# A change to a kernel

A Trainium2 kernel in raw Bass. Each change is traced through the code before it is run; then its result is given, and at the end why.

## The inputs

From the reference program:

~~~python
D_MODEL = 1024
BATCH = 1
SEQ = 512
DEPTH = 2
DEC_BATCH = 8
DEC_SEQ = 16
PAST_LEN = 512
CHUNK = 64
Q_BLOCK = 128
MIX_DIM = D_MODEL
D_FF = 2816
FFN_RES = 0.5
EPS = 1e-6
MLA_HEADS = 8
MLA_NOPE = 64
MLA_ROPE = 32
MLA_V = 64
MLA_Q_LORA = 256
MLA_KV_LORA = 128
ROPE_THETA = 10000.0
MLA_SCALE = (MLA_NOPE + MLA_ROPE) ** -0.5
ML_HEADS = 4
ML_DK = 64
ML_DV = 64
ML_CONV = 4
HG_HEADS = 4
HG_DK = 64
HG_DV = 64
SPLIT_SIZES = (MLA_Q_LORA, MLA_KV_LORA, MLA_ROPE,
               2 * ML_HEADS * ML_DK, ML_HEADS * ML_DV, ML_HEADS * ML_DV, ML_HEADS, ML_HEADS,
               HG_HEADS * HG_DK, HG_HEADS * HG_DK, HG_HEADS * HG_DV, HG_HEADS * HG_DV)
IN_DIM = sum(SPLIT_SIZES)
kernel_name = 'hybrid_stream_mla_mlstm_hgrn2_step'
~~~

The reference program's inputs, by name, type and shape:

~~~text
x_prompt: float32 [1, 512, 1024]
x_sample: float32 [8, 16, 1024]
cache_ckv: float32 [2, 8, 512, 128]
cache_kpe: float32 [2, 8, 512, 32]
state_mlstm_c: float32 [2, 8, 4, 64, 64]
state_mlstm_n: float32 [2, 8, 4, 64]
state_mlstm_m: float32 [2, 8, 4]
state_mlstm_conv: float32 [2, 8, 3, 512]
state_hgrn: float32 [2, 8, 4, 64, 64]
ln_gains: float32 [2, 6, 1024]
w_ffn_in: float32 [2, 2, 1024, 5632]
w_ffn_out: float32 [2, 2, 2816, 1024]
w_in: float32 [2, 1024, 2472]
w_out: float32 [2, 1024, 1024]
mla_q_norm: float32 [2, 256]
mla_kv_norm: float32 [2, 128]
mla_w_uq: float32 [2, 256, 768]
mla_w_uk: float32 [2, 128, 8, 64]
mla_w_uv: float32 [2, 128, 8, 64]
ml_conv_w: float32 [2, 4, 512]
ml_conv_b: float32 [2, 512]
ml_gate_bias: float32 [2, 2, 4]
hg_lb_raw: float32 [2, 256]
hg_norm: float32 [2, 64]
~~~

## The kernel

This version passes the check below. Parts that the changes do not touch are left out, as marked.

~~~python
from contextlib import ExitStack
import numpy as np
import concourse.bass as bass
from concourse import mybir
F32 = mybir.dt.float32
F32R = mybir.dt.float32r
U8 = mybir.dt.uint8
ACT = mybir.ActivationFunctionType
ALU = mybir.AluOpType
AX_X = mybir.AxisListType.X
P = 128
LAYERS, D, DFF = 2, 1024, 2816
TP, NSEQ, TS = 512, 8, 16
T = TP + NSEQ * TS
HALF = T // 2
KD = D // P
TILES = T // P
# ... lines 18 to 24 stand in the diff
MH, DK = 4, 64
AUG = DK + 1
EPS = 1e-6
FAR = 1e30
PARTS = (4, 6, 6, 6)
HT, HMAX = sum(PARTS), max(PARTS)
DOWN = KD
PART_AT = [sum(PARTS[:p]) + p * DOWN for p in range(len(PARTS))]
# ... lines 33 to 88 left out
def shape_constants():
    inv = (10000.0 ** (-np.arange(0, ROPE, 2, dtype=np.float32) / ROPE)).astype(np.float32)
    pos = np.concatenate([np.arange(TP), np.tile(PAST + np.arange(TS), NSEQ)]).astype(np.float32)
# ... lines 92 to 117 left out
    owner = (np.arange(P)[:, None] // TS == np.arange(NSEQ)[None, :]).astype(np.float32)
# ... lines 119 to 122 left out
    def __init__(self, sem, per_layer, credit=0):
        self.sem, self.per_layer, self.credit = sem, per_layer, credit
    def nth(self, l, k):
        return self.sem, l * self.per_layer + (k + 1 + self.credit)
class Step:
    def __init__(self, event, k):
        self.event, self.sem, self.k = event, event.sem, k
    def nth(self, l, k):
        return self.event.nth(l, self.k + k)
class Chain:
    def __init__(self, eng, sem):
        self.eng, self.sem, self.n = eng, sem, 0
# ... lines 135 to 138 left out
def encoder(nc, A, O):
    ctx = ExitStack()
    ctx.enter_context(nc.allow_non_contiguous_dma(reason="single columns of small states and biases"))
    def tile(stack, name, shape, dt=F32):
        return stack.enter_context(nc.sbuf_tensor(name, shape, dt))
    def sem(name):
        return ctx.enter_context(nc.semaphore(name))
    def steps(name, n):
        whole = event(name, n)
        return [Step(whole, k) for k in range(n)]
    def event(name, per_layer, credit=0):
        return Event(sem(name), per_layer, credit)
    X = tile(ctx, "x", [P, KD, T])
    Y = tile(ctx, "y", [P, KD, T])
    s_w = ExitStack()
# ... lines 154 to 156 left out
    s_w.close()
    QKC = tile(ctx, "qkc", [P, 4, T])
    G3 = tile(ctx, "g3", [P, T])
    s_w = ExitStack()
    GOING = tile(s_w, "going", [MH, T])
    s_w.close()
# ... lines 163 to 170 left out
    s_w = ExitStack()
# ... lines 172 to 174 left out
    s_w.close()
    s_w = ExitStack()
# ... lines 177 to 179 left out
    s_w.close()
    DD0 = tile(ctx, "dd0", [P, 2, T])
    QK0 = tile(ctx, "qk0", [P, 2, T])
    DD1 = tile(ctx, "dd1", [P, 2, T])
    LVL = tile(ctx, "lvl", [P, NLEV, P], U8)
# ... lines 185 to 190 stand in the diff
    IDENT = tile(ctx, "ident", [P, P])
    ONES = tile(ctx, "ones", [P, P])
# ... lines 193 to 199 left out
    PS = ctx.enter_context(nc.psum_tensor("ps", [P, 8, 512], F32))
    SY, SX = UB[:, 0, :], UB[:, 1, :]
    END_X, END_Y = (0, 6, 0, 6, 0), (4, 6, 0, 4, 6)
    psf = PS[:, :, :].rearrange("p b n -> p (b n)")
    s_io = ExitStack()
    XIO = tile(s_io, "xio", [P, TILES, D])
    s_yg = ExitStack()
    YG = tile(s_yg, "yg", [P, KD, T])
    s_yg.close()
    s_io.close()
    s_xn = ExitStack()
    XH = tile(s_xn, "xh", [P, KD, T], F32R)
    XL = tile(s_xn, "xl", [P, KD, T], F32R)
    s_in = ExitStack()
# ... lines 214 to 217 left out
    s_in.close()
    s_h = ExitStack()
    tile(s_h, "gap_t4", [P, HMAX * T + PARTS[0] * T])
    T4 = tile(s_h, "t4", [P, QUARTERS, HALF])
    s_h.close()
    s_h = ExitStack()
# ... lines 224 to 226 left out
    s_h.close()
    s_h = ExitStack()
# ... lines 229 to 232 left out
    s_h.close()
    s_hg, s_vo, s_ml, s_mla = ExitStack(), ExitStack(), ExitStack(), ExitStack()
    HI = tile(s_hg, "hi", [P, TILES, MH, DK])
    HGG = tile(s_hg, "hgg", [P, TILES, MH, DK])
    s_im = ExitStack()
    CSS = tile(s_im, "css", [P, 2, NSEQ, 2 * AUG])
    CST = tile(s_im, "cst", [P, 2, 2 * AUG])
    s_im.close()
# ... lines 241 to 245 left out
    EXTS = tile(s_ml, "exts", [P, 4, NSEQ, TS + 3])
# ... lines 247 to 249 left out
    KPER = tile(s_mla, "kper", [P, T])
    WUQ = tile(s_mla, "wuq", [P, 2, H, P])
    WUK = tile(s_mla, "wuk", [P, H, NOPE])
    WUV = tile(s_mla, "wuv", [P, H * 64])
    s_mla.close()
# ... lines 255 to 264 left out
    s_ml.close()
    s_ho = ExitStack()
# ... lines 267 to 270 left out
    s_ho.close()
    s_ho = ExitStack()
    WRAW3 = tile(s_ho, "wraw3", [P, KD, 256])[:, :, :]
    s_ho.close()
    s_vo.close()
    s_hg.close()
# ... lines 277 to 283 stand in the diff
    QT = tile(s_p, "qt", [P, 2, T])
    KT = tile(s_p, "kt", [P, 2, TP])
    VM = tile(s_p, "vm", [P, PT_, H * 64])
    PB = tile(s_p, "pb", [P, 2, TP])
# ... lines 288 to 306 stand in the diff
    QG = tile(s_w, "qg", [P, 2, T])
    DARG = tile(s_w, "darg", [P, MH, P])
# ... lines 309 to 318 left out
    QM2 = tile(s_w, "qm2", [P, 2, 2, P])
    s_w.close()
# ... lines 321 to 328 stand in the diff
    PTA = ATB[:, AT_HALF:2 * AT_HALF, :]
    BC, KK = HF, Y[:, 6:8, :]
# ... lines 331 to 354 left out
    xc_act, xc_dve = event("xc_act", 2 * n_x), event("xc_dve", 2 * n_x)
    h_ready, ss_sb = event("h_ready", n_s + 2), event("ss_sb", 4 * n_s)
# ... lines 357 to 369 stand in the diff
    ql_ps, ql_sb = event("ql_ps", H), event("ql_sb", H)
    NT = H * PT_
    s_ps, nm_sb, exp_sb = event("s_ps", NT), event("nm_sb", NT), event("exp_sb", NT)
    t_ps, pt_sb = event("t_ps", NT), event("pt_sb", NT)
# ... lines 374 to 380 stand in the diff
    spv_ps, ol_sb = event("spv_ps", NSEQ), event("ol_sb", NSEQ)
    uo_ps, mla_done = event("uo_ps", 1), event("mla_done", 1)
# ... lines 383 to 389 left out
    ga_sb, gl_sb, ge_sb, gt_sb = steps("gates_act", 4)
    gab_sb, gd_sb = steps("gates_dve", 2)
# ... lines 392 to 395 left out
        event(n, TILES) for n in ("nb_ps", "mk_ps", "wexp_sb", "wt_sb", "kw_sb"))
# ... lines 397 to 401 left out
    za_sb, zs_sb, zd_sb, bc_sb = steps("hgrn_dve", 4)
    zl_sb, zk_sb, ze_sb = steps("hgrn_act", 3)
# ... lines 404 to 408 left out
        event(n, TILES) for n in ("kdt_sb", "ho_ps", "hsq_sb", "hrs_sb", "hr_sb", "oo_sb"))
# ... lines 410 to 479 left out
    def _(sp):
        def load(u, b, pieces, hold=False, behind=2):
            sp.wait_ge(lo_ready, u - behind + 3)
            if hold:
                held(sp)
            for dst, src in pieces:
                sp.dma_start(dst, src).then_inc(loaded[b], LOAD_INC // len(pieces))
# ... lines 487 to 525 left out
        def mixers(l):
# ... lines 527 to 534 left out
            sp.wait_ge(*tok_sb.nth(l, 0))
            bring(hg_in, DROP, A["c_drop"])
            sp.wait_ge(*qk_ps.nth(l, 2 * H - 1))
# ... lines 538 to 571 left out
        sp.dma_start(IDENT[:, :], A["c_ident"]).then_inc(x_in, 16)
# ... lines 573 to 589 left out
    def _(pe):
# ... lines 591 to 869 left out
        def mla_prep(l):
# ... lines 871 to 882 left out
            mm.then_inc(wukt_ps.sem, 1)
            for t in range(TILES):
                mm = pe.transpose(psf[:, 5 * 512 + t * P:5 * 512 + (t + 1) * P], CKVT[:, t * P:(t + 1) * P], IDENT[:, :])
            mm.then_inc(tok_ps.sem, 1)
            for t in range(PT_):
                if t == 0:
                    pe.wait_ge(*wukt_sb.nth(l, 0))
                if t == 2:
                    pe.wait_ge(*tok_sb.nth(l, 0))
# ... lines 892 to 930 left out
        def head_queries(l, h, half):
            if h:
                pe.wait_ge(*q_ready.nth(l, 2 * (h - 1) + half))
                pe.wait_ge(*qk_sb.nth(l, 2 * (h - 1) + half))
                if half:
                    pe.wait_ge(*ql_sb.nth(l, h - 1))
# ... lines 937 to 947 left out
        def head_latents(l, h):
            pe.wait_ge(*qk_sb.nth(l, 2 * h + 1))
            pe.wait_ge(*q_ready.nth(l, 2 * h + 1))
            if h:
                pe.wait_ge(*ql_sb.nth(l, h - 1))
            pe.matmul(PS[:, 2, 0:P], WUKT[:, h, :], QT[0:NOPE, h % 2, TP:T], start=True, stop=True)
            pe.matmul(PS[0:ROPE, 1, HALF:HALF + P], PAIR, QT[NOPE:P, h % 2, TP:T], start=True, stop=True)\
# ... lines 955 to 967 left out
        def attend_transpose(l, n):
# ... lines 969 to 972 left out
            for k in range(i + 1):
                mm = pe.transpose(PS[:, 5, k * P:(k + 1) * P], PB[:, n % 2, k * P:(k + 1) * P], IDENT[:, :])
# ... lines 975 to 986 left out
        def pair_rows(l, pair):
            pe.wait_ge(*rs_sb.nth(l, pair))
            pe.wait_ge(*kt_sb.nth(l, min(2 * pair + 3, H - 1)))
            for i in range(PT_):
                for e in range(2):
                    mm = pe.matmul(PS[64 * e:64 * e + 64, 7, i * P:(i + 1) * P], RS[:, i, e:e + 1].broadcast_to([P, 64]),
                                   IDENT[:, :], start=True, stop=True)
            mm.then_inc(rb_ps.sem, 1)
        def gate_columns(l):
            pe.wait_ge(*ge_sb.nth(l, 0))
            pe.wait_ge(ml_in, 16 + (l + 1) * 64)
            pe.wait_ge(*ql_sb.nth(l, H - 1))
            pe.wait_ge(*q_ready.nth(l, 2 * H - 1))
            pe.wait_ge(*qk_sb.nth(l, 2 * H - 1))
            held(pe)
            for t in range(TILES):
                pe.transpose(psf[:, t * P:(t + 1) * P], G3[:, t * P:(t + 1) * P], IDENT[:, :])
            for g in range(2):
                mm = pe.matmul(PS[:, 1, 256 + g * 12:256 + (g + 1) * 12], SELG[0:MH, g, :], WIE[:, :],
                               start=True, stop=True)
# ... lines 1007 to 1032 stand in the diff
                pe.wait_ge(*spt_sb.nth(l, b - 1))
            pe.wait_ge(*sp_sb.nth(l, b))
            if b >= 2:
                pe.wait_ge(*ol_sb.nth(l, b - 2))
            for k in range(4):
                pe.transpose(PS[:, 2, k * P:(k + 1) * P], SP[:, b % 2, k * P:(k + 1) * P], IDENT[:, :])
            pe.transpose(PS[:, 3, 0:P], PNEW[:, b, :], IDENT[:, :]).then_inc(spt_ps.sem, 1)
        def stream_values(l, b):
# ... lines 1041 to 1043 left out
            for k in range(5):
                keys = CC[b % CBUF][:, k, :] if k < 4 else CTOK[:, PT_, :]
                mm = pe.matmul(latent_out(), keys, SPT[:, b % 2, k * P:(k + 1) * P],
                               start=k == 0, stop=k == 4)
            mm.then_inc(spv_ps.sem, 1)
        def mla(l):
# ... lines 1050 to 1056 left out
            for n in range(NT):
                h, i = divmod(n, PT_)
                if i == 1 and h + 1 < H:
                    head_queries(l, h + 1, 1)
                if n + 2 < NT:
                    attend_scores(l, n + 2)
                if i == 0 and h % 2 and h + 1 < H:
                    pair_keys(l, h // 2 + 1)
                if i == 2 and h + 2 < H:
                    head_queries(l, h + 2, 0)
                if i == 3 and h + 1 < H:
                    head_latents(l, h + 1)
                if n + 1 < NT:
# ... lines 1070 to 1072 left out
                if n == NT - 3:
                    gate_columns(l)
                if n == NT - 1:
# ... lines 1076 to 1078 left out
                if h % 2:
                    attend_values(l, n)
            pair_rows(l, H // 2 - 1)
# ... lines 1082 to 1089 stand in the diff
            stream_keys(l, 1)
            stream_rope_keys(l, 1)
            level_step(l, 1)
# ... lines 1093 to 1115 left out
            for h in range(H):
                row = 64 * (h % 2)
                mm = pe.matmul(PS[row:row + 64, 3, (h // 2) * P:(h // 2 + 1) * P], WUV[:, h * 64:(h + 1) * 64],
# ... lines 1119 to 1121 left out
        def recurrent(l):
            def front(t):
# ... lines 1124 to 1130 left out
                for h in range(MH):
                    mm = pe.matmul(PS[:, 0, h * P:(h + 1) * P], SEL[:, h, :], UB[:, 1, cut],
# ... lines 1133 to 1146 left out
                for g in range(2):
                    pe.transpose(PS[:, 1, 256 + g * P:256 + (g + 1) * P], QKC[:, 2 + g, cut], IDENT[:, :])
                    if t:
                        pe.matmul(PS[:, 2, 256 + g * P:256 + (g + 1) * P], SELG[:, g, :], UB[:, 0, cut],
# ... lines 1151 to 1156 left out
                for g in range(2):
                    mm = pe.transpose(PS[:, 3, g * P:(g + 1) * P], KDF[:, g, cut], IDENT[:, :])
# ... lines 1159 to 1192 left out
            def sample_mlstm_update():
# ... lines 1194 to 1197 left out
                for h in range(MH):
                    row = 64 * (h % 2)
# ... lines 1200 to 1232 left out
            def sample_hgrn_update():
                pe.wait_ge(*hm_sb.nth(l, PT_))
                pe.wait_ge(*cst_sb.nth(l, PT_ - 1))
                for h in range(MH):
                    row = 64 * (h % 2)
# ... lines 1238 to 1306 left out
    def _(act):
        chain = Chain(act, act_chain)
        def run(out, in_, func, **kw):
            return nc.scalar.activation(out, in_, func, **kw)
# ... lines 1311 to 1343 left out
        def square_last(l, h, u):
# ... lines 1345 to 1350 left out
            run(GB[:, 1, cut], Y[:, KD - 1, cut], ACT.Square).then_inc(sq_ready.sem, 1)
        def square_half(l, stage, k, h, evicted):
# ... lines 1353 to 1355 left out
            run(GB[:, k % 2, cut], Y[:, k, cut], ACT.Square).then_inc(sq_ready.sem, 1)
# ... lines 1357 to 1416 left out
        def square_y(l, k, u, stage):
            act.wait_ge(drained, u + 3)
            act.wait_ge(*sq_added.nth(l, POST_AT[stage] + k - 1))
            run(GB[:, k % 2, :], Y[:, k, :], ACT.Square).then_inc(sq_ready.sem, 1)
        def silu(l, j, h, done):
            act.wait_ge(*done)
            run(GB[:, j, :], GB[:, j, :], ACT.Silu).then_inc(silu_ready.sem, 1)
        def high_h(l, j, k, done):
            act.wait_ge(*done)
            run(HH[:, k, :], UB[:, j, :], ACT.Copy).then_inc(hh_ready.sem, 1)
# ... lines 1427 to 1448 left out
        def strassen_up(l, f, p, base):
            at, n = base + PART_AT[p], PARTS[p]
            h0 = f * HT + sum(PARTS[:p])
            def gate_2(q):
                act.wait_ge(*gate_ready.nth(l, h0 + q))
                run(GB[:, q % 2, N2], GB[:, q % 2, N2], ACT.Silu).then_inc(silu_ready.sem, 1)
            for q in range(n):
# ... lines 1456 to 1470 left out
                run(GB[:, j, N2], b, ACT.Copy).then_inc(pc_sb.sem, 1)
# ... lines 1472 to 1476 left out
                run(UB[:, j, N1], b, ACT.Copy).then_inc(pc_sb.sem, 1)
# ... lines 1478 to 1556 left out
        def proj(l):
            for n in range(PROJ_UNITS):
# ... lines 1559 to 1569 left out
                if n == 6:
# ... lines 1571 to 1573 left out
                    run(GB[:, :, :], CQ[:, :, :], ACT.Square)
# ... lines 1575 to 1578 left out
                if n >= 8:
                    act.wait_ge(*mla_ms.nth(l, n - 8))
                    r = GB[:, n - 8, :]
# ... lines 1582 to 1593 left out
        def mla(l):
            def head_queries(h, half):
# ... lines 1596 to 1599 left out
                run(QT[0:NOPE, h % 2, half * HALF:(half + 1) * HALF], PS[0:NOPE, half, 0:HALF], ACT.Copy,
                    scale=MLA_SCALE).then_inc(qk_sb.sem, 1)
            def head_keys(h):
                act.wait_ge(*keys_ps.nth(l, h // 2))
                if h >= 2:
                    act.wait_ge(*s_ps.nth(l, PT_ * (h - 1) - 1))
                run(KT[0:NOPE, h % 2, :], PS[64 * (h % 2):64 * (h % 2) + 64, 7 if h > 1 else 2, :], ACT.Copy).then_inc(kt_sb.sem, 1)
# ... lines 1607 to 1613 stand in the diff
                act.wait_ge(*nm_sb.nth(l, n))
                if n >= 2:
# ... lines 1616 to 1620 left out
            def transposed(n):
                h, i = divmod(n, PT_)
                act.wait_ge(*t_ps.nth(l, n))
                before = PT_ * (h // 2) + i - (2 if h % 2 and i >= 2 else 2 if h % 2 else PT_)
# ... lines 1625 to 1630 stand in the diff
                    act.wait_ge(cn_stored, 32 * (l + 1))
                run(Y[:, pair, 0:TP], PS[:, 7, :], ACT.Copy).then_inc(rb_sb.sem, 1)
            def gates_in():
                act.wait_ge(stored, l * (16 * LAYER_STORES) + 16 * 4)
                run(R[0:MH, :], MISC[32:32 + MH, :], ACT.Identity, bias=GBIAS[32:36, l:l + 1])
                run(GB[0:MH, 0, :], MISC[0:MH, :], ACT.Identity, bias=GBIAS[0:4, l:l + 1]).then_inc(ga_sb.sem, 1)
            def gates_log():
                act.wait_ge(*gab_sb.nth(l, 0))
                chain.link(run(GB[0:MH, 1, :], GB[0:MH, 1, :], ACT.Exp, scale=-1.0))
                run(GB[0:MH, 1, :], GB[0:MH, 1, :], ACT.Ln, bias=ONES[0:MH, 0:1]).then_inc(gl_sb.sem, 1)
            def first_tap(c):
# ... lines 1642 to 1645 left out
                run(QKC[:, c, TP:T].rearrange("p (b t) -> p b t", t=TS), EXTS[:, c, :, 0:TS], ACT.Identity,
                    scale=w, bias=b).then_inc(tap_sb.sem, 1)
            def gates_exp():
                act.wait_ge(*gd_sb.nth(l, 0))
                act.wait_ge(*ml_zero.nth(l, 0))
                run(G3[64:68, :], GB[0:MH, 0, :], ACT.Exp, scale=-1.0)
                run(G3[96:100, :], GB[0:MH, 1, :], ACT.Exp)
                run(WIE[:, 0:PT_], UB[0:MH, 0, ENDS_P], ACT.Exp)
                chain.link(run(WIE[:, PT_:12], UB[0:MH, 0, ENDS_S], ACT.Exp))
                run(UB[0:MH, 0, :], UB[0:MH, 0, :], ACT.Exp).then_inc(ge_sb.sem, 1)
# ... lines 1656 to 1663 left out
            act.wait_ge(*wukt_ps.nth(l, 0))
            run(WUKT[:, :, :].rearrange("n (a h) c -> n a (h c)", a=2), PS[0:NOPE, 3:5, :], ACT.Copy)\
                .then_inc(wukt_sb.sem, 1)
            act.wait_ge(*tok_ps.nth(l, 0))
            run(R[:, 0:TILES * ROPE].rearrange("p (t c) -> p t c", c=ROPE),
                PS[:, 7, 0:TILES * QK].rearrange("p (t c) -> p t c", c=QK)[:, :, NOPE:QK], ACT.Copy)
            run(CTOK[:, :, :].rearrange("p t c -> p (t c)"), psf[:, 5 * 512:5 * 512 + T], ACT.Copy)\
                .then_inc(tok_sb.sem, 1)
# ... lines 1672 to 1679 left out
            for n in range(NT):
                h, i = divmod(n, PT_)
                if i == 1 and h + 1 < H:
# ... lines 1683 to 1685 left out
                if n + 1 < NT:
# ... lines 1687 to 1689 left out
                if n + 2 < NT:
                    probabilities(n + 2)
                if i == 0 and h % 2 and h + 1 < H:
                    head_keys(h + 1)
                if i == 2:
                    if h + 2 < H:
                        head_queries(h + 2, 0)
                    if h % 2 and h + 2 < H:
# ... lines 1698 to 1703 left out
                    gates_log()
                if n in (2, 5, 6, 8):
# ... lines 1706 to 1719 stand in the diff
                    act.wait_ge(*spt_ps.nth(l, b - 2))
                run(SP[:, b % 2, :], psf[:, 4 * 512:4 * 512 + PAST + TS], ACT.Exp,
                    bias=MX[:, b % 2, 1:2], accum_out=MX[:, b % 2, 2:3]).then_inc(sexp_sb.sem, 1)
            def stream_transposed(b):
                act.wait_ge(*spt_ps.nth(l, b))
                if b >= 2:
                    act.wait_ge(*spv_ps.nth(l, b - 2))
# ... lines 1727 to 1733 stand in the diff
            stream_transposed(0)
            stream_exp(1)
            for b in range(NSEQ):
# ... lines 1737 to 1744 left out
                if b == 0:
                    act.wait_ge(ml_in, 16 + (l + 1) * 64)
                    run(MASKR[:, :, :], MASK[:, :, :], ACT.Copy)
                    run(IDR[:, :], IDENT[:, :], ACT.Copy).then_inc(mr_sb.sem, 1)
# ... lines 1749 to 1767 left out
        def recurrent(l):
# ... lines 1769 to 1775 left out
            def keys(t):
# ... lines 1777 to 1790 left out
            for t in range(2):
                weights(t)
                keys(t)
            for t in range(PT_):
                inverse_rms(t)
                if t + 2 < TILES:
                    weights(t + 2)
                    keys(t + 2)
# ... lines 1799 to 1821 left out
        def wout(l):
# ... lines 1823 to 1826 left out
            for n in range(2):
# ... lines 1828 to 1831 left out
                for c in range(2):
                    act.wait_ge(*sq_added.nth(l, POST_AT[1] + 2 * n + c - 1))
                    run(GB[:, c, :], Y[:, 2 * n + c, :], ACT.Square).then_inc(sq_ready.sem, 1)
# ... lines 1835 to 1885 left out
    def _(dve):
        chain = Chain(dve, dve_chain)
        V = nc.vector
# ... lines 1889 to 1897 left out
        def split_last_out_lo(l):
            dve.wait_ge(hi_ready, unit(l, WOUT, 0, 3) + 1)
            V.tensor_tensor(WL[:, 1, :, :], WRAW3, WH[:, 1, :, :].bitcast(F32), ALU.subtract).then_inc(lo_ready, 1)
        def split_lo_d(l, base, k, n):
            dve.wait_ge(hi_ready, unit(l, base, 0, k) + 1)
            hi, lo = down_w(k, n)
            V.tensor_tensor(lo, down_raw(k, n), hi.bitcast(F32), ALU.subtract).then_inc(lo_ready, 1)
# ... lines 1905 to 1928 left out
        def gated(l, j, h):
            dve.wait_ge(*silu_ready.nth(l, h))
            V.tensor_tensor(UB[:, j, :], GB[:, j, :], UB[:, j, :], ALU.mult).then_inc(h_ready.sem, 1)
        def strassen_up(l, f, p, base):
            at, n = base + PART_AT[p], PARTS[p]
            h0 = f * HT + sum(PARTS[:p])
            def gate_2(q):
                j, u = q % 2, unit(l, at, 0, q)
                dve.wait_ge(unit_done, u + 3)
                V.tensor_tensor(GB[:, j, N2], PS[:, 4 * j + 2, 0:HALF], GB[:, j, N2], ALU.add).then_inc(drained, 1)
            def gate_2_r(q):
                j, u = q % 2, unit(l, at, 0, q)
                dve.wait_ge(drained, u + 3)
                V.tensor_tensor(GB[:, j, N2], GB[:, j, N2], R[:, N2], ALU.mult).then_inc(gate_ready.sem, 1)
            for q in range(n):
# ... lines 1944 to 1965 left out
                V.tensor_tensor(GB[:, j, N1], a, R[:, N1], ALU.mult).then_inc(pu_sb.sem, 1)
                dve.wait_ge(*pc_sb.nth(l, 3 * g + COPY_U3))
                V.tensor_tensor(UB[:, j, N2], c, UB[:, j, N1], ALU.add).then_inc(pu_sb.sem, 1)
                dve.wait_ge(*pd_ps.nth(l, LASTP * g + 5))
                V.tensor_tensor(UB[:, j, N1], d, UB[:, j, N1], ALU.add).then_inc(pu_sb.sem, 1)
# ... lines 1971 to 1980 left out
        def combined(l, f, c):
# ... lines 1982 to 1987 left out
            V.scalar_tensor_tensor(out=T4[:, c, :], in0=x2[:, N1], scalar=g2, in1=t[:, 1, :],
                                   op0=ALU.mult, op1=ALU.subtract).then_inc(xc_dve.sem, 1)
# ... lines 1990 to 1997 left out
        def plain_up(l, f, base):
            n, h0 = PARTS[0], f * HT
            for k in range(n):
# ... lines 2001 to 2023 left out
                V.tensor_tensor(*up, two(GB[:, j, :]), ALU.mult).then_inc(drained, 1)
# ... lines 2025 to 2174 left out
        def hgrn_log_sigmoids(l):
# ... lines 2176 to 2178 left out
            V.tensor_tensor(KK, ZL, HF[:, :, :], ALU.subtract).then_inc(zs_sb.sem, 1)
# ... lines 2180 to 2204 left out
        def rotated_keys(l):
            R_, S_ = slice(NOPE, QK), slice(QK, P)
            dve.wait_ge(mla_in, (l + 1) * 96)
            heads = WUQ[:, :, :, :].rearrange("p c h q -> p (c h) q")
# ... lines 2209 to 2219 left out
        def scaled_latents(l):
            dve.wait_ge(*mla_r.nth(l, 0))
            for c in range(2):
                V.scalar_tensor_tensor(out=CQ[:, c, :], in0=CQ[:, c, :], scalar=gain(l, G_Q + c),
                                       in1=GB[:, 0, :], op0=ALU.mult, op1=ALU.mult)
            dve.wait_ge(*mla_r.nth(l, 1))
            V.scalar_tensor_tensor(out=CKVT[:, :], in0=CKVT[:, :], scalar=gain(l, G_KV),
                                   in1=GB[:, 1, :], op0=ALU.mult, op1=ALU.mult).then_inc(cq_ready.sem, 1)
        gate_steps = {8: output_gate, 1: hgrn_abs, 2: hgrn_log_sigmoids, 3: hgrn_difference, 5: hgrn_sums}
        def proj(l):
            for n in range(PROJ_UNITS):
# ... lines 2231 to 2255 left out
                elif n in (4, 5):
                    for part in range(2):
# ... lines 2258 to 2260 left out
                        ins = V.tensor_tensor(EXTS[:, c, :, 3:3 + TS],
                                              PS[:, q + 1, TP - HALF:HALF].rearrange("p (b t) -> p b t", t=TS),
                                              R[:, TP:T].rearrange("p (b t) -> p b t", t=TS), ALU.mult)
# ... lines 2264 to 2275 left out
        def mla(l):
            def rotated(h, half):
# ... lines 2278 to 2281 left out
                V.scalar_tensor_tensor(out=QT[NOPE:P, h % 2, half * HALF:(half + 1) * HALF],
                                       in0=PS[NOPE:P, half, 0:HALF], scalar=MLA_SCALE,
                                       in1=ROPET[:, half * HALF:(half + 1) * HALF],
                                       op0=ALU.mult, op1=ALU.mult).then_inc(q_ready.sem, 1)
            def maximum(n):
                i = n % PT_
                dve.wait_ge(*s_ps.nth(l, n))
# ... lines 2289 to 2294 stand in the diff
            def pair_output(pair):
                dve.wait_ge(*pv_ps.nth(l, PT_ * pair + PT_ - 1))
# ... lines 2297 to 2320 left out
            zf, ab = R[0:MH, :], GB[0:MH, 1, :]
            lf, bc, a2, li, a = UB[0:MH, 0, :], UB[0:MH, 1, :], UB[0:MH, 0, :], GB[0:MH, 0, :], G3[0:MH, :]
            g, mt = R[0:MH, :], GB[0:MH, 0, :]
# ... lines 2324 to 2327 left out
            def gate_forget():
                dve.wait_ge(*gl_sb.nth(l, 0))
                dve.wait_ge(level_in, 16 + (l + 1) * 64)
                chain.link(V.scalar_tensor_tensor(out=lf, in0=zf, scalar=0.0, in1=ab, op0=ALU.min,
                                                  op1=ALU.subtract))
            def gate_sums():
                chain.link(V.tensor_tensor_scan(bc, GOING[:, :], lf, 0.0, ALU.mult, ALU.add))
            def gate_sources():
                dve.wait_ge(*ml_zero.nth(l, 0))
                chain.link(V.tensor_tensor(a, li, bc, ALU.subtract))
                V.tensor_copy(a2, a)
            def gate_starts():
                dve.wait_ge(hg_in, 16 + l * 80 + 16)
                V.tensor_copy(DROP[:, P:TP:P], UB[0:MH, 1, P - 1:TP - 1:P])
                V.memset(MPV[:, 0:1], 0.0)
                chain.link(V.tensor_copy(MPV[:, PT_:12], M0[:, :]))
                chain.link(V.tensor_tensor(UB[0:MH, 0, TP:T:TS], G3[0:MH, TP:T:TS], M0[:, :], ALU.max))
            def gate_maxima():
                chain.link(V.tensor_tensor_scan(g, DROP, a2, 0.0, ALU.add, ALU.max))
            def gate_ends():
# ... lines 2348 to 2350 left out
                chain.link(V.tensor_copy(MPV[:, 1:PT_], GB[0:MH, 0, P - 1:TP - 1:P]))
            GATE_CUTS = ((slice(0, TP), 0, PT_, P), (slice(TP, T), PT_, 12, TS))
            def gate_starts_exponents():
                for cut, n0, n1, w in GATE_CUTS:
                    rows = lambda ap: ap.rearrange("h (n t) -> h n t", t=w)
                    V.tensor_tensor(rows(UB[0:MH, 0, cut]), spread(MPV[:, n0:n1], w), rows(R[0:MH, cut]), ALU.subtract)
            def gate_ends_exponents():
                for cut, n0, n1, w in GATE_CUTS:
                    rows = lambda ap: ap.rearrange("h (n t) -> h n t", t=w)
                    V.tensor_tensor(rows(GB[0:MH, 1, cut]), rows(G3[0:MH, cut]), spread(GE[:, n0:n1], w), ALU.subtract)
            def gate_negative():
                V.tensor_scalar(UB[0:MH, 1, :], g, -1.0, None, ALU.mult).then_inc(gd_sb.sem, 1)
            for half in range(2):
                rotated(0, half)
            V.tensor_copy(CNT[:, :, :].rearrange("p c (b r) -> p c b r", r=3), EXTS[:, :, :, TS:TS + 3])\
# ... lines 2366 to 2373 left out
            for n in range(NT):
# ... lines 2375 to 2396 left out
                if n % PT_ == PT_ - 1 and n // PT_ + 1 < H:
                    rotated(n // PT_ + 1, 1)
                maximum(n)
                if n % PT_ == 0 and n // PT_ + 1 < H:
                    rotated(n // PT_ + 1, 0)
                if n % 8 == 1 and n > 8:
# ... lines 2403 to 2411 stand in the diff
                dve.wait_ge(*ss_ps.nth(l, b))
                V.reduce_max(MX[:, b % 2, 1:2], psf[:, 4 * 512:4 * 512 + PAST + TS], AX_X, negate=True)\
                    .then_inc(snm_sb.sem, 1)
            def stream_output(b):
# ... lines 2416 to 2422 stand in the diff
                V.tensor_scalar(PNEW[:, b, b * TS:(b + 1) * TS], SP[:, b % 2, PAST:PAST + TS], MX[:, b % 2, 3:4],
                                None, ALU.mult)
                V.tensor_scalar(SP[:, b % 2, 0:PAST], SP[:, b % 2, 0:PAST], MX[:, b % 2, 3:4], None, ALU.mult)\
                    .then_inc(sp_sb.sem, 1)
            stream_maximum(0)
# ... lines 2428 to 2433 stand in the diff
            scaled(l, 2)
            m = 3
# ... lines 2436 to 2441 stand in the diff
                level(m + 1)
                if b + 2 < NSEQ:
# ... lines 2444 to 2467 left out
        def recurrent(l):
# ... lines 2469 to 2544 left out
            V.tensor_tensor(WL[:, 0, :, :], WRAW, WH[:, 0, :, :].bitcast(F32), ALU.subtract).then_inc(lo_ready, 1)
# ... lines 2546 to 2610 left out
        V.tensor_tensor(LB[:, 0, :], PAR[:, b0 + 2:b0 + 4], PAR[:, b0:b0 + 2], ALU.subtract).then_inc(dve_setup, 1)
# ... lines 2612 to 2617 left out
        V.scalar_tensor_tensor(out=HB[:, 1, 0:4].rearrange("p (a b) -> p a b", b=2), in0=LB[:, 0:2, :], scalar=0.0,
                               in1=LB[:, 2:4, :], op0=ALU.min, op1=ALU.subtract).then_inc(dve_setup, 1)
# ... lines 2620 to 2634 left out
    def _(pool):
        chain = Chain(pool, pool_chain)
        G = nc.gpsimd
        def low_h(l, j, h, k):
            pool.wait_ge(*hh_ready.nth(l, h))
            held(pool)
            G.tensor_tensor(HL[:, k, :], UB[:, j, :], HH[:, k, :].bitcast(F32), ALU.subtract).then_inc(hl_ready.sem, 1)
        def ffn(l, f, base):
            for p, n in enumerate(PARTS):
                for k in range(n):
                    low_h(l, k % 2, f * HT + sum(PARTS[:p]) + k, k)
            sum_y(l, 2 * f)
        def sum_y(l, stage):
            if stage == 1:
                pool.wait_ge(*sq_ready.nth(l, SQ_POST[stage]))
                held(pool)
                G.memset(SY, 0.0).then_inc(sq_added.sem, 1)
            def add(k, cut, done, squares):
# ... lines 2653 to 2655 left out
                G.tensor_tensor(SY[:, cut], SY[:, cut], GB[:, k % 2, cut], ALU.add).then_inc(sq_added.sem, 1)
# ... lines 2657 to 2666 left out
        def load(s, dst, src):
            held(pool)
            pool.dma_start(dst, src).then_inc(s, 16)
# ... lines 2670 to 2672 left out
        def mla(l):
            pool.wait_ge(unit_done, unit(l, PROJ, 0, 1) + 3)
            for c in range(2):
                load(mla_in, WUQ[:, c, :, 0:QK], A["mla_w_uq"][l, c * P:(c + 1) * P].rearrange("p (h q) -> p h q", q=QK))
            load(mla_in, WUK[:, :, :], A["mla_w_uk"][l])
            load(mla_in, WUV[:, :], A["mla_w_uv"][l].rearrange("c h v -> c (h v)"))
            held(pool)
            G.memset(KPER[0:NOPE, :], 0.0).then_inc(kper_zero.sem, 1)
            pool.wait_ge(*r_ready.nth(l, 3))
            load(mla_in, UB[:, 1, 0:P + ROPE], A["c_swap"])
            load(mla_in, ROPET, A["c_rope"])
            pool.wait_ge(*zk_sb.nth(l, 0))
            held(pool)
            for g in range(2):
                ins = G.tensor_scalar(KK[:, g, :], KK[:, g, :], HB[:, l, 4 + g:5 + g], None, ALU.mult)
# ... lines 2688 to 2695 stand in the diff
            G.memset(VA[:, :, :, DK:AUG], 1.0).then_inc(ext_zero.sem, 1)
            pool.wait_ge(*bc_sb.nth(l, 0))
# ... lines 2698 to 2704 left out
            for j in range(2):
                ins = G.tensor_copy(KT[NOPE:P, j, :], KPER[NOPE:P, 0:TP])
# ... lines 2707 to 2714 left out
            G.memset(G3[:, :], 0.0).then_inc(ml_zero.sem, 1)
            G.memset(ATB[:, 0:AT_HALF, :], 0.0).then_inc(ml_zero.sem, 1)
# ... lines 2717 to 2721 left out
            pool.wait_ge(*tok_sb.nth(l, 0))
            ktok = R[:, 0:TILES * ROPE].rearrange("p (t c) -> p t c", c=ROPE)
# ... lines 2724 to 2732 left out
                    tap_of(l, h // 2, c)
            for c in range(4):
# ... lines 2735 to 2747 stand in the diff
            cache(2)
            for b in range(3, NSEQ):
                if b >= CBUF:
                    if b <= CBUF + 2:
# ... lines 2752 to 2754 left out
                    pool.wait_ge(*spv_ps.nth(l, b - CBUF))
# ... lines 2756 to 2759 left out
            G.memset(ST[:, :, :], 0.0)
            for cut, w in ((slice(0, TP), P), (slice(TP, T), TS)):
                b = BC[:, :, cut].rearrange("p g (n t) -> p g n t", t=w)
                ins = G.tensor_tensor(KDF[:, :, cut].rearrange("p g (n t) -> p g n t", t=w),
                                      b[..., w - 1:w].broadcast_to(list(b.shape)), b, ALU.subtract)
            ins.then_inc(kd_sb.sem, 1)
            pool.wait_ge(*qe_sb.nth(l, 0))
            G.tensor_tensor(KDF[:, :, :], KDF[:, :, :], KK[:, :, :], ALU.mult).then_inc(kd_sb.sem, 1)
        def tap_of(l, tap, c):
# ... lines 2769 to 2772 left out
            G.tensor_scalar(TAP[:, 0:TP], EXTP[:, c, tap:tap + TP], w, None, ALU.mult)
            chain.link(G.tensor_scalar(TAP[:, TP:T].rearrange("p (b t) -> p b t", t=TS), EXTS[:, c, :, tap:tap + TS], w, None,
                                       ALU.mult))
            ins = G.tensor_tensor(QKC[:, c, :], QKC[:, c, :], TAP, ALU.add)
# ... lines 2777 to 2781 left out
        def distances(l, n):
# ... lines 2783 to 2788 left out
            G.tensor_tensor(left(DD[n % 2]), ref, lb, ALU.subtract)
            G.tensor_tensor(right(DD[n % 2]), rb, ref, ALU.subtract).then_inc(hd_sb.sem, 1)
        def recurrent(l):
            def masked(out, of):
                for b in range(2):
                    ins = G.tensor_copy(out[:, :, b, :].rearrange("p g (i q t) -> p g i q t", q=2, t=TS)[:, :, :, b, :],
                                  of[:, :, TP:T].rearrange("p g (i q t) -> p g i q t", q=2, t=TS)[:, :, :, b, :])
                return ins
            def of_streams(out, of):
                for b in range(NSEQ):
                    ins = G.tensor_scalar(out[:, b, :], of, OWN[:, b:b + 1], None, ALU.mult)
# ... lines 2800 to 2802 left out
            G.memset(SS[:, :, :, :], 0.0).then_inc(ss_zero.sem, 1)
            pool.wait_ge(*qe_sb.nth(l, 1))
            held(pool)
            G.memset(CST[:, :, :], 0.0).then_inc(cs_zero.sem, 1)
            G.memset(CSS[:, :, :, :], 0.0).then_inc(cs_zero.sem, 1)
            G.memset(QM2[:, :, :, :], 0.0)
            chain.link(G.memset(QM[:, :, :, :], 0.0))
# ... lines 2810 to 2854 left out
    arrays, ins, outs = {}, {}, {}
    for name, a in [(n, _np.ascontiguousarray(inputs[n])) for n in _INS] + list(shape_constants().items()):
        arrays[f"in_{name}_dram"] = a
        ins[name] = nc.dram_tensor(f"in_{name}_dram", a.shape, _mybir.dt.from_np(a.dtype), kind="ExternalInput").ap()
# ... lines 2859 to 2864 left out
~~~

## The check

Each version is built for the chip and then run in the instruction-level simulator with its race detector on. The run must end, and the outputs must be finite and agree with the reference within bounds. A version can fail by a data race, a semaphore race, a deadlock, NaN or inf, wrong values, a read of memory that it has not written, or a refusal by the build. The simulator fills memory that was never written with NaN and refuses most reads of bytes that still belong to an earlier tile.

## Change 1, to the kernel above

~~~diff
--- before.py
+++ after.py
@@ -18,7 +18,8 @@
 PT_ = TP // P
 PAST = 512
 CBUF = 4
-CACHE_TURNS = [len(range(c, NSEQ, CBUF)) for c in range(CBUF)]
+CACHE_LOADS = [2, 2] + [4] * (NSEQ - 2)
+CACHE_TURNS = [sum(CACHE_LOADS[c::CBUF]) for c in range(CBUF)]
 H, NOPE, ROPE, QL, KVL = 8, 64, 32, 256, 128
 QK = NOPE + ROPE
 MLA_SCALE = float(QK) ** -0.5
@@ -185,6 +186,9 @@
     AT = tile(ctx, "at", [P, TILES, 2, 2, P])
     QK1 = tile(ctx, "qk1", [P, 2, T])
     SELG = tile(ctx, "selg", [P, 2, P])
+    s_w = ExitStack()
+    KPR = tile(s_w, "kpr", [3 * ROPE, 2, T], F32R)
+    s_w.close()
     GB = tile(ctx, "gb", [P, 2, T])
     UB = tile(ctx, "ub", [P, 2, T])
     R = tile(ctx, "r", [P, T])
@@ -277,7 +281,10 @@
     s_xn.close()
     s_w = ExitStack()
     QLAT = tile(s_w, "qlat", [P, NSEQ, H, TS])
-    QPE = tile(s_w, "qpe", [P, NSEQ, H, TS])
+    s_q = ExitStack()
+    QPR = tile(s_q, "qpr", [3 * ROPE, NSEQ, H, TS], F32R)
+    s_q.close()
+    QPE = tile(s_w, "qpe", [P, NSEQ, H, TS])[3 * ROPE:P, :, :, :]
     CTOK = tile(s_w, "ctok", [P, TILES, KVL])
     s_p = ExitStack()
     WUKT = tile(s_p, "wukt", [NOPE, H, P])
@@ -288,19 +295,19 @@
     PTB = tile(s_p, "ptb", [P, 2, TP])
     s_p.close()
     CC2 = tile(s_w, "cc2", [P, 2, 4, KVL])
-    CK2 = tile(s_w, "ck2", [P, 2, 4, ROPE])
+    CK3 = tile(s_w, "ck3", [P, 2, 4, 3, ROPE])
     CT = tile(s_w, "ct", [P, 2, PAST])
     SP = tile(s_w, "sp", [P, 2, PAST + TS])
     PNEW = tile(s_w, "pnew", [P, NSEQ, P])
     SPT = tile(s_w, "spt", [P, 2, T])
     OLAT = tile(s_w, "olat", [P, H, P])
-    KN = tile(s_w, "kn", [ROPE, P])
-    tile(s_w, "gap_mx", [P, 608])
+    KN = tile(s_w, "kn", [3 * ROPE, P], F32R)
+    tile(s_w, "gap_mx", [P, 96])
     MX = tile(s_w, "mx", [P, 4, 4])
     SUMS = tile(s_w, "sums", [P, 2, PT_, 2])
     RS = tile(s_w, "rs", [P, PT_, 2])
     s_w.close()
-    ROPET, SWAP, PAIR, KPT = UB[NOPE:P, 0, :], UB[0:QK, 1, 0:P], UB[NOPE:P, 1, P:P + ROPE], GB
+    ROPET, SWAP, PAIR = UB[NOPE:P, 0, :], UB[0:QK, 1, 0:P], UB[NOPE:P, 1, P:P + ROPE]
     TAP = MISC[:, :]
     SC, DROP = PB[0:NSEQ * 3, 0, :], KPER[0:MH, :]
     s_w = ExitStack()
@@ -321,8 +328,7 @@
     y45 = Y[:, 4:6, :].rearrange("p c t -> p (c t)")
     CC = [y45[:, b * 512:(b + 1) * 512].rearrange("p (k c) -> p k c", k=4) for b in range(2)] + \
         [CC2[:, b, :, :] for b in range(2)]
-    CK = [y45[:, 1024 + b * P:1024 + (b + 1) * P].rearrange("p (k c) -> p k c", k=4) for b in range(2)] + \
-        [CK2[:, b, :, :] for b in range(2)]
+    CK = [y45[:, 1024 + b * P:1024 + (b + 1) * P].rearrange("p (k c) -> p k c", k=4) for b in range(2)]
     DD, QKL = (DD0, DD1), (QK0, QK1)
     AT_HALF = TILES * 2
     ATB = AT[:, :, :, :, :].rearrange("p t e g q -> p (t e g) q")
@@ -357,13 +363,14 @@
     ph_sb, pl_sb, pd_ps = event("ph_sb", 4 * n_s), event("pl_sb", 4 * n_s), event("pd_ps", LASTP * n_s)
     pc_sb, pu_sb = event("pc_sb", 3 * n_s), event("pu_sb", 3 * n_s)
     mla_in = sem("mla_in")
-    wukt_ps, wukt_sb = event("wukt_ps", 1), event("wukt_sb", 1)
+    wukt_ps, tok_ps = steps("prep_ps", 2)
+    wukt_sb = event("wukt_sb", 1)
     proj_sb = event("proj_sb", 2)
     rt_ps = event("rt_ps", 1)
     mla_sq, mla_ms, mla_r = event("mla_sq", 1), event("mla_ms", 2), event("mla_r", 2)
     cq_ready, kswap_ps, kpe_ready = event("cq_ready", 1), event("kswap_ps", 1), event("kpe_ready", 1)
     kper_zero, kt_rope = event("kper_zero", 1), event("kt_rope", 1)
-    tok_ps, tok_sb = event("tok_ps", 1), event("tok_sb", 1)
+    tok_sb = event("tok_sb", 1)
     v_ps, v_sb = event("v_ps", PT_), event("v_sb", PT_)
     qk_ps, qk_sb, q_ready = event("qk_ps", 2 * H), event("qk_sb", 2 * H), event("q_ready", 2 * H)
     keys_ps, kt_sb = event("keys_ps", H // 2), event("kt_sb", H)
@@ -374,7 +381,9 @@
     pv_ps = event("pv_ps", NT // 2)
     rs_sb, rb_ps, rb_sb, o_sb = (event(n, H // 2) for n in ("rs_sb", "rb_ps", "rb_sb", "o_sb"))
     cache_in = [sem(f"cache_in{c}") for c in range(CBUF)]
-    pn_zero, kn_sb = event("pn_zero", 3), event("kn_sb", 1)
+    pn_zero, rope_act, rope_dve = event("pn_zero", 1), event("rope_act", 3), event("rope_dve", 2 + NSEQ)
+    qh_sb, kn_sb = Step(rope_act, 0), Step(rope_act, 2)
+    qlo_sb, klo_sb = Step(rope_dve, 0), Step(rope_dve, 2)
     ct_ps, ct_sb = event("ct_ps", NSEQ), event("ct_sb", NSEQ)
     ss_ps, snm_sb, sexp_sb = event("ss_ps", NSEQ), event("snm_sb", NSEQ), event("sexp_sb", NSEQ)
     sp_sb, spt_ps, spt_sb = event("sp_sb", NSEQ), event("spt_ps", NSEQ), event("spt_sb", NSEQ)
@@ -1007,26 +1016,36 @@
             mm.then_inc(gt_ps.sem, 1)
         def stream_keys(l, b):
             c = b % CBUF
-            pe.wait_ge(cache_in[c], (l * CACHE_TURNS[c] + (b // CBUF + 1)) * 32)
+            pe.wait_ge(cache_in[c], (l * CACHE_TURNS[c] + sum(CACHE_LOADS[c:b + 1:CBUF])) * 16)
             if b:
                 pe.wait_ge(*ct_sb.nth(l, b - 1))
             for k in range(4):
                 pe.transpose(PS[:, 0, k * P:(k + 1) * P], CC[c][:, k, :], IDENT[:, :])
         def stream_rope_keys(l, b):
+            if b:
+                pe.wait_ge(*klo_sb.nth(l, b - 1))
             for k in range(4):
-                mm = pe.transpose(PS[0:ROPE, 1, k * P:(k + 1) * P], CK[b % CBUF][:, k, :], IDENT[:, :])
+                cut = slice(k * P, (k + 1) * P)
+                if b >= 2:
+                    mm = pe.transpose(PS[0:3 * ROPE, 1, cut], CK3[:, b % 2, k, :, :].rearrange("p e c -> p (e c)"), IDENT[:, :])
+                    continue
+                pe.transpose(PS[0:ROPE, 1, cut], CK[b][:, k, :], IDENT[:, :])
+                for e in range(1, 3):
+                    mm = pe.matmul(PS[e * ROPE:(e + 1) * ROPE, 1, cut], CK[b][:, k, :], IDENT[:, :], start=True, stop=True)
             mm.then_inc(ct_ps.sem, 1)
         def stream_scores(l, b):
             pe.wait_ge(*ct_sb.nth(l, b))
             if b:
                 pe.wait_ge(*sexp_sb.nth(l, b - 1))
             ql = QLAT[:, b, :, :].rearrange("c h t -> c (h t)")
-            qp = QPE[:, b, :, :].rearrange("c h t -> c (h t)")
-            qn = QPE[0:ROPE, b, :, :].rearrange("c h t -> c (h t)")
+            qp = QPR[:, b, :, :].rearrange("c h t -> c (h t)")
             pe.matmul(PS[:, 4, :], ql, CT[:, b % 2, :], start=True, stop=False)
-            pe.matmul(PS[:, 4, :], qp, KPT[:, b % 2, 0:PAST], start=False, stop=True)
             pe.matmul(PS[:, 5, 0:TS], ql, CKVT[:, TP + b * TS:TP + (b + 1) * TS], start=True, stop=False)
-            pe.matmul(PS[:, 5, 0:TS], qn, KN[:, b * TS:(b + 1) * TS], start=False, stop=True)\
+            if b == 0:
+                pe.wait_ge(*qlo_sb.nth(l, 1))
+            pe.wait_ge(*klo_sb.nth(l, b))
+            pe.matmul(PS[:, 4, :], qp, KPR[:, b % 2, 0:PAST], start=False, stop=True)
+            pe.matmul(PS[:, 5, 0:TS], qp, KN[:, b * TS:(b + 1) * TS], start=False, stop=True)\
                 .then_inc(ss_ps.sem, 1)
         def stream_transpose(l, b):
             if b:
@@ -1082,8 +1101,6 @@
             pe.wait_ge(*exp_sb.nth(l, NT - 1))
             held(pe)
             spin(PS[:, 4, :], 2)
-            pe.wait_ge(*kn_sb.nth(l, 0))
-            pe.wait_ge(*pn_zero.nth(l, 1))
             stream_scores(l, 0)
             pe.wait_ge(*o_sb.nth(l, H // 2 - 1))
             level_step(l, 0)
@@ -1607,7 +1624,7 @@
             def latent_queries(h):
                 act.wait_ge(*ql_ps.nth(l, h))
                 run(QLAT[:, :, h, :], PS[:, 2, 0:P].rearrange("p (b t) -> p b t", t=TS), ACT.Copy)
-                run(QPE[0:ROPE, :, h, :], PS[0:ROPE, 1, HALF:HALF + P].rearrange("p (b t) -> p b t", t=TS), ACT.Copy)\
+                run(QPE[:, :, h, :], PS[0:ROPE, 1, HALF:HALF + P].rearrange("p (b t) -> p b t", t=TS), ACT.Copy)\
                     .then_inc(ql_sb.sem, 1)
             def probabilities(n):
                 h, i = divmod(n, PT_)
@@ -1625,6 +1642,11 @@
                 if before >= 0:
                     act.wait_ge(*pv_ps.nth(l, before))
                 run(weights_of(h, i)[:, 0:(i + 1) * P], PS[:, 5, 0:(i + 1) * P], ACT.Copy).then_inc(pt_sb.sem, 1)
+            def rope_high(n, heads):
+                act.wait_ge(*ql_sb.nth(l, heads.stop - 1))
+                for row in (0, 2 * ROPE):
+                    ins = run(QPR[row:row + ROPE, :, heads, :], QPE[:, :, heads, :], ACT.Copy)
+                ins.then_inc(qh_sb.sem, 1)
             def pair_rows(pair):
                 act.wait_ge(*rb_ps.nth(l, pair))
                 if pair == 2:
@@ -1706,14 +1728,17 @@
                     first_tap((2, 5, 6, 8).index(n))
                 if n == 17:
                     gates_exp()
+                if n == 22:
+                    rope_high(0, slice(0, 6))
                 if n == NT - 3:
+                    rope_high(1, slice(6, H))
                     gate_columns()
             def stream_keys(b):
                 act.wait_ge(*ct_ps.nth(l, b))
                 if b >= 2:
                     act.wait_ge(*ss_ps.nth(l, b - 2))
                 run(CT[:, b % 2, :], PS[:, 0, :], ACT.Copy)
-                run(KPT[0:ROPE, b % 2, 0:PAST], PS[0:ROPE, 1, :], ACT.Copy).then_inc(ct_sb.sem, 1)
+                run(KPR[:, b % 2, 0:PAST], PS[0:3 * ROPE, 1, :], ACT.Copy).then_inc(ct_sb.sem, 1)
             def stream_exp(b):
                 act.wait_ge(*snm_sb.nth(l, b))
                 if b >= 2:
@@ -1727,7 +1752,9 @@
                 run(SPT[:, b % 2, :], psf[:, 1024:1024 + T], ACT.Copy).then_inc(spt_sb.sem, 1)
             act.wait_ge(stored, l * (16 * LAYER_STORES) + 16 * 6)
             stream_keys(0)
-            run(KN[:, :], KPER[NOPE:QK, TP:T], ACT.Copy).then_inc(kn_sb.sem, 1)
+            for e in range(3):
+                ins = run(KN[e * ROPE:(e + 1) * ROPE, :], KPER[NOPE:QK, TP:T], ACT.Copy)
+            ins.then_inc(kn_sb.sem, 1)
             pair_rows(H // 2 - 1)
             stream_exp(0)
             stream_keys(1)
@@ -2289,6 +2316,10 @@
                 chain.link(V.memset(PS[0:64, 3 + n % 2, i * P + 64:(i + 1) * P], -FAR))
                 V.reduce_max(MX[:, n % 4, 1:2], PS[:, 3 + n % 2, 0:(i + 1) * P], AX_X, negate=True)\
                     .then_inc(nm_sb.sem, 1)
+            def rope_low(n, heads):
+                dve.wait_ge(*qh_sb.nth(l, n))
+                V.tensor_tensor(QPR[ROPE:2 * ROPE, :, heads, :], QPE[:, :, heads, :], QPR[0:ROPE, :, heads, :].bitcast(F32),
+                                ALU.subtract).then_inc(qlo_sb.sem, 1)
             def inverse_sums(pair):
                 dve.wait_ge(*exp_sb.nth(l, 8 * pair + 7))
                 V.reciprocal(RS[:, :, :], SUMS[:, pair % 2, :, :]).then_inc(rs_sb.sem, 1)
@@ -2403,9 +2434,10 @@
                     inverse_sums(n // 8 - 1)
                 if n % 8 == 4 and n > 8:
                     pair_output(n // 8 - 1)
-                if n == 2:
-                    V.memset(KPT[ROPE:64, :, 0:PAST], 0.0)
-                    V.memset(KPT[64:P, :, 0:PAST], 0.0)
+                if n == 24:
+                    rope_low(0, slice(0, 6))
+                if n == NT - 1:
+                    rope_low(1, slice(6, H))
             inverse_sums(H // 2 - 1)
             pair_output(H // 2 - 1)
             def stream_maximum(b):
@@ -2416,7 +2448,15 @@
                 dve.wait_ge(*spv_ps.nth(l, b))
                 V.tensor_copy(OLAT[:, :, b * TS:(b + 1) * TS],
                               latent_out().rearrange("p (h t) -> p h t", t=TS)).then_inc(ol_sb.sem, 1)
-            dve.wait_ge(*pn_zero.nth(l, 2))
+            def stream_keys_low(b):
+                dve.wait_ge(*ct_sb.nth(l, b))
+                low = slice(2 * ROPE, 3 * ROPE)
+                V.tensor_tensor(KPR[low, b % 2, 0:PAST], PS[low, 1, :], KPR[low, b % 2, 0:PAST].bitcast(F32), ALU.subtract)\
+                    .then_inc(klo_sb.sem, 1)
+            dve.wait_ge(*kn_sb.nth(l, 0))
+            V.tensor_tensor(KN[2 * ROPE:, :], KPER[NOPE:QK, TP:T], KN[2 * ROPE:, :].bitcast(F32), ALU.subtract)
+            stream_keys_low(0)
+            dve.wait_ge(*pn_zero.nth(l, 0))
             def stream_normalise(b):
                 dve.wait_ge(*sexp_sb.nth(l, b))
                 chain.link(V.reciprocal(MX[:, b % 2, 3:4], MX[:, b % 2, 2:3]))
@@ -2428,6 +2468,7 @@
             level(0)
             stream_normalise(0)
             level(1)
+            stream_keys_low(1)
             stream_maximum(1)
             level(2)
             stream_normalise(1)
@@ -2436,6 +2477,7 @@
             for b in range(NSEQ):
                 level(m)
                 if b + 2 < NSEQ:
+                    stream_keys_low(b + 2)
                     stream_maximum(b + 2)
                 if b == NSEQ - 1:
                     stream_output(b)
@@ -2688,8 +2730,13 @@
             ins.then_inc(kk_sb.sem, 1)
             def cache(b):
                 c = b % CBUF
-                load(cache_in[c], CC[c], A["cache_ckv"][l, b].rearrange("(k p) c -> p k c", p=P))
-                load(cache_in[c], CK[c], A["cache_kpe"][l, b].rearrange("(k p) c -> p k c", p=P))
+                load(cache_in[c], CC[c], A["cache_ckv"][l, b].rearrange("(p k) c -> p k c", p=P))
+                keys = A["cache_kpe"][l, b].rearrange("(p k) c -> p k c", p=P)
+                if b < 2:
+                    load(cache_in[c], CK[c], keys)
+                else:
+                    for e in range(3):
+                        load(cache_in[c], CK3[:, b % 2, :, e, :], keys)
             pool.wait_ge(drained, unit(l, PROJ, 0, 6) + 3)
             held(pool)
             G.memset(EXTP[:, :, 0:3], 0.0)
@@ -2735,13 +2782,10 @@
                 tap_of(l, 3, c)
             pool.wait_ge(*hd_sb.nth(l, 3))
             held(pool)
-            G.memset(QPE[ROPE:64, :, :, :], 0.0).then_inc(pn_zero.sem, 1)
-            G.memset(QPE[64:P, :, :, :], 0.0).then_inc(pn_zero.sem, 1)
             pool.wait_ge(*gd_sb.nth(l, 0))
             store(O["p_m"][l, 0].rearrange("(h a) -> h a", a=1), GB[0:MH, 0, TP - 1:TP])
             store(O["s_m"][l].rearrange("b (h a) -> h b a", a=1), GB[0:MH, 0, ENDS_S].unsqueeze(2))
             pool.wait_ge(*pv_ps.nth(l, NT // 2 - 1))
-            pool.wait_ge(*pn_zero.nth(l, 1))
             held(pool)
             G.memset(ATB[:, AT_HALF:2 * AT_HALF, :], 0.0).then_inc(ml_zero.sem, 1)
             G.memset(PNEW[:, :, :], 0.0).then_inc(pn_zero.sem, 1)
~~~

### Trace

1. Hunks in order.
 - `CACHE_LOADS` feeds `CACHE_TURNS`.
 - `KPR` [96, 2, T] F32R sits at `GB`'s address.
 - `QPR` [96, 8, 8, 16] F32R sits at `QPE`'s address; `QPE` becomes partitions 96..127.
 - `CK2` becomes `CK3` (three copies); `KN` gets 96 rows of F32R; `gap_mx` shrinks from 608 to 96; `KPT` goes.
 - `CK` keeps two slots.
 - `wukt_ps` and `tok_ps` become two steps of one semaphore.
 - `pn_zero` shrinks to 1; `rope_act` (3) and `rope_dve` (10) are new.
 - PE: `stream_keys` waits on the new counts; `stream_rope_keys` fills 96 rows of bank 1; `stream_scores` uses `QPR`, `KPR` and `KN`, with waits on `qlo_sb` and `klo_sb`.
 - ACT: `QPE` copy, `rope_high`, the wide key copy, three `KN` copies.
 - DVE: `rope_low`, the `KN` subtraction, `stream_keys_low`; two memsets go.
 - Pool: `cache` reorders rows and makes 4 loads from b = 2; two `QPE` memsets and a wait go.

2. Do the cache counts close? `sum(CACHE_LOADS[c::CBUF])` gives 6, 6, 8, 8. For c = 0, b = 0 waits for 2·16 = 32 and b = 4 for (2+4)·16 = 96 in layer 0; layer 1 starts from 6·16. `load` adds 16 each time: two loads for b < 2, and one `CC` plus three `CK3` loads afterwards. For c = 2, b = 6 waits for 8·16 = 128. The counts match. Both caches use `"(p k) c -> p k c"`, so scores and values share one permutation.

3. Do the step numbers close? `rope_act` gets qh at 1 and 2 and kn at 3 per layer; `kn_sb.nth(l, 0)` is 3l+3. `rope_dve` gets qlo at 1 and 2, then klo at 3..10; `klo_sb.nth(l, b)` is 10l+3+b, and DVE issues b = 0, 1, then b+2 up to 7. `prep_ps` is raised by PE at both places, in code order: 1, then 2. Each has one raising engine; closed.

4. Do the moved tiles fit? `CK3` takes 2·4·3·32·4 = 3072 bytes against 1024; the gap falls from 2432 to 384 bytes. Growth and shrinkage are both 2048, so `MX` stays put. `KPR` is 2·640·4 = 5120 bytes, as is `GB`. `QPR` and `QPE` are 4096 each, on partitions 0..95 and 96..127, which do not overlap. Space closes.

5. Is every byte of the contraction written? `rope_high` writes rows 0..31 and 64..95 of `QPR` for heads 0..5 and then 6..7. `rope_low` writes rows 32..63 for the same heads. `KPR` and `KN` get all 96 rows from ACT, then rows 64..95 are replaced by the remainder. The products are hi·hi, lo·hi and hi·lo, so the removed zeroing is not needed.

6. Can the new waits form a cycle? `rope_low(0)` stands after `maximum(24)`, while ACT's `rope_high(0)` at n = 22 comes after `probabilities(24)`, which needs that maximum; it is already issued. `rope_low(1)` after `maximum(31)` and `rope_high(1)` at n = 29 behave alike. `klo(0)` follows `pair_output(3)`, whose PE `pair_rows` stands before `stream_scores(0)`. No cycle in the printed lines.

7. Is PSUM bank 1 ordered? ACT reads it after `ct_ps`; DVE's `stream_keys_low(b)` waits for `ct_sb`; PE's next `stream_rope_keys` waits for `klo_sb.nth(l, b - 1)`. ACT's rewrite of a `KPR` slot waits for `ss_ps` of b-2. The three engines take turns; closed.

8. Are the new DVE operands legal? Three subtractions are added.
 - `KN`: in0 `KPER[NOPE:QK, TP:T]` starts at partition 64; in1 `KN[2 * ROPE:, :]` starts at 64. Equal.
 - Keys: in0 `PS[low, 1, :]` is PSUM; in1 `KPR[low, ...]` is the only SBUF input. Nothing to compare.
 - Queries: `V.tensor_tensor(QPR[ROPE:2 * ROPE, :, heads, :], QPE[:, :, heads, :], QPR[0:ROPE, :, heads, :].bitcast(F32), ALU.subtract)`. `QPE` is `tile(...)[3 * ROPE:P, :, :, :]`, so in0 starts at partition 96. in1 starts at partition 0. Both are SBUF tensors, in quadrants 3 and 0.
 The Trainium skill's VectorE page says the compiler back end compares the start partitions of a `tensor_tensor`'s SBUF inputs and refuses the instruction with NCC_IBIR297 when they differ. It also describes such an instruction as one that can hang a later DVE instruction. Starts 96 and 0 differ, and the mismatch does not depend on scheduling: the instruction is emitted in every layer at n = 24 and n = 31.

9. Could another copy at partition 96 make in1 legal? `rope_high` puts the high part at rows 0 and 64 only, and the instruction names rows 0..31. The finding stands.

10. Are the ACT operands legal? `QPE` receives PSUM partitions 0..31 at 96, `QPR` receives 96 at 0 and 64, and `KN` receives 64 at 0, 32 and 64. Each is a single tensor input with 32 partitions; the two-input rule does not apply.

11. Are recycled slots safe? `CK3[:, b % 2]` for b = 4 reuses the slot of b = 2, while Pool's printed wait is `spv_ps` of b-4 = 0. Whether PE transposes stream 2's keys before stream 0's values is in lines left out. `KN` now lies in `PTB`'s second slot: `KN` begins at byte 39552 of the `QLAT` region and that slot spans 38400..40448. Its order against the last probability-times-value matmul also rests on lines left out. Both remain possible races, not shown ones.

12. Weighing. The counts, steps and space close, as does the `KPR`/PSUM hand-over. The slot reuse in step 11 is open, and would matter only once a run starts. The `rope_low` operands at partitions 96 and 0 meet a stated compile-time rule, certain on every schedule and ahead of any simulation. The forecast is a refusal by the build.

Verdict before the run: the build refuses it (chance of passing: 14 in 100).

### Result

The version failed with a data race.

~~~text
RaceCondition: Single-core race (core 0)
WRITE(kn) without proper synchronization with prior op READ(ptb) which is PE instruction #4417, but this WRITE is only synchronized with PE instructions through #4411.
Prior Instruction I-5144 :  PE Matmult out=[dt.float32@ps_set+265600:[[4096, 64], [1, 128]]] in=[dt.float32@ptb_set+768:[[1024, 128], [1, 128]], dt.float32@vm_set+1472:[[2048, 128], [1, 64]]] start_tensor_calc=False stop_tensor_calc=False tile_size=(128, 64) tile_position=(0, 64) 
Current Instruction I-17081 : ACT Activation out=[dt.float32r@kn_set:[[128, 32], [1, 128]]] in=[dt.float32@kper_set+41472:[[640, 32], [1, 128]], 0, 1, 0] func=ActivationFunctionType.Copy 
~~~

## Trying a fix

Step 11 names this overlap. ACT's `WRITE(kn)` meets PE #4417's read at `ptb_set+768`, block 2 of the second `PTB` slot, while ACT is ordered only through #4411. ACT needs the last `pv_ps`. Step 11's `CK3` reuse gets an explicit `ct_ps` wait too.

~~~diff
--- before.py
+++ after.py
@@ -1753,4 +1753,5 @@
             act.wait_ge(stored, l * (16 * LAYER_STORES) + 16 * 6)
             stream_keys(0)
+            act.wait_ge(*pv_ps.nth(l, NT // 2 - 1))
             for e in range(3):
                 ins = run(KN[e * ROPE:(e + 1) * ROPE, :], KPER[NOPE:QK, TP:T], ACT.Copy)
@@ -2798,4 +2799,5 @@
                         distances(l, b)
                     pool.wait_ge(*spv_ps.nth(l, b - CBUF))
+                    pool.wait_ge(*ct_ps.nth(l, b - 2))
                 cache(b)
             pool.wait_ge(*conv_sb.nth(l, 1))
~~~

The last `pv_ps` step of a layer covers all probability-times-value matmuls, and ACT has already issued their weights, so its wait should close the race without a cycle. The Pool wait needs stream b-2's keys, loaded earlier, and both waits count increments of one engine. No count or space changes. The main risk is a second hidden fault, at another moved tile or in the left-out lines. Chance of passing: 77 in 100.

The patched version passed the check.

The run confirms that ordering ACT's `KN` copies after the last `pv_ps` step closes the reported race; the patched version was not run on a chip. That wait cures the fault. It gives up the copies' overlap with the last `attend_values`. The `ct_ps` wait guesses at left-out lines: no run shows a `CK3` race or tests the wait alone.

## Why change 1 failed

The message's read lies in `attend_values` of head 7, i = 3. PE raises `ct_ps` for `stream_keys(0)` without covering that read, so ACT's wait there cannot protect the slot. Before the change `KN` lay at 37504..38016, in the first slot, whose last reader would be i = 2; that earlier place is likely what protected the copy.

The Trainium skill's TensorE page says that matmuls complete in program order, so a step raised at the end of the last `attend_values` covers its earlier blocks. A chip is exposed too: its engines order themselves only by semaphores, though whether the write would actually arrive early is not run.

The trace in hindsight. Step 12 and the verdict went wrong as a forecast. They took the NCC_IBIR297 rule for a certain refusal, yet this build produced a program that reached the race detector. The start partitions that step 8 reads, 96 and 0, are right. The page speaks of the vendor's compiler back end, and nothing printed shows that this build applies that check. The patched version keeps that `tensor_tensor`, with inputs at partitions 96 and 0, so the simulator settles neither the vendor compiler's refusal nor the page's hang hazard on a chip.

Step 11 had the right bytes but left the order open as hidden, though printed lines point to it. On PE, everything from `pair_rows(l, H // 2 - 1)` to `stream_scores(l, 0)` is printed and holds no `stream_keys(l, 0)`. Those transposes therefore likely come before the loop's last `attend_values(l, n)`, and `ct_ps` cannot cover it.

Step 4's space count is right, but it closed on `MX` staying put; what `KN` now overlaid was asked only in step 11.

To carry over. When a resized tile shifts its neighbours over closed tiles, find each shifted tile's new predecessor bytes and check that its first write is ordered after their last reads and writes, not merely after a nearby instruction on the same engine.
